# A change to a kernel

A Trainium2 kernel in raw Bass. Each change is traced through the code before it is run; then its result is given, and at the end why.

## The inputs

From the reference program:

~~~python
D_MODEL = 1024
BATCH = 1
SEQ = 128
DEPTH = 1
DEC_BATCH = 1
DEC_SEQ = 1024
PAST_LEN = 256
GRID_W = 64
GLA_HEADS = 4
GLA_DV = (D_MODEL // 2) // GLA_HEADS
GLA_DK = GLA_DV // 2
GLA_GATE_RANK = 16
GLA_GATE_NORM = 16.0
GLA_CHUNK = 64
HEAD_DIM = 64
ATT_HEADS = (D_MODEL // 2) // HEAD_DIM
KV_HEADS = ATT_HEADS // 4
Q_BLOCK = 128
ROPE_THETA = 10000.0
ROPE_AXIS_PAIRS = HEAD_DIM // 4
N_EXPERTS = 32
TOP_K = 4
EXPERT_FF = D_MODEL
SWIGLU_LIMIT = 7.0
SWIGLU_ALPHA = 1.702
RMS_EPS = 1e-6
SPLIT_SIZES = (GLA_HEADS * GLA_DK, GLA_HEADS * GLA_DK, GLA_HEADS * GLA_DV, GLA_HEADS * GLA_DV,
               GLA_GATE_RANK, GLA_GATE_RANK,
               ATT_HEADS * HEAD_DIM, KV_HEADS * HEAD_DIM, KV_HEADS * HEAD_DIM)
D_IN = sum(SPLIT_SIZES)
D_MIX = GLA_HEADS * GLA_DV + ATT_HEADS * HEAD_DIM
kernel_name = "hybrid_gla_gqa_moe_diffusion_step"
~~~

The reference program's inputs, by name, type and shape:

~~~text
x_prompt: float32 [1, 128, 1024]
x_sample: float32 [1, 1024, 1024]
c: float32 [1, 1024]
cache_k: float32 [1, 1, 256, 2, 64]
cache_v: float32 [1, 1, 256, 2, 64]
state_gla_fwd: float32 [1, 1, 4, 64, 128]
state_gla_bwd: float32 [1, 1, 4, 64, 128]
c_ctx: float32 [1024]
w_ada: float32 [1, 1024, 6144]
b_ada: float32 [1, 6144]
norm_mix: float32 [1, 1024]
w_in: float32 [1, 1024, 2336]
w_gate_f: float32 [1, 16, 256]
b_gate_f: float32 [1, 256]
w_gate_b: float32 [1, 16, 256]
b_gate_b: float32 [1, 256]
gla_norm: float32 [1, 128]
q_norm: float32 [1, 64]
k_norm: float32 [1, 64]
w_out: float32 [1, 1024, 1024]
norm_ffn: float32 [1, 1024]
w_router: float32 [1, 1024, 32]
b_router: float32 [1, 32]
w_gu: float32 [1, 32, 1024, 2048]
b_gu: float32 [1, 32, 2048]
w_down: float32 [1, 32, 1024, 1024]
b_down: float32 [1, 32, 1024]
final_norm: float32 [1024]
~~~

## The kernel

This version passes the check below. Parts that the changes do not touch are left out, as marked.

~~~python
import math
import itertools
import concourse.bass as bass
from concourse import mybir
from contextlib import ExitStack, contextmanager
P = 128
class Chain:
    def __init__(self, eng, sem):
        self.eng, self.sem, self.base, self.n = eng, sem, 0, 0
    def start(self, base=0):
        self.base, self.n = base, 0
    def link(self, ins):
# ... lines 13 to 15 left out
def trunk_kernel(nc, t_in, t_out):
# ... lines 17 to 30 left out
    NE = t_in["w_router"].shape[2]
# ... lines 32 to 34 left out
    H = 512
# ... lines 36 to 39 left out
    UNIT = 64
    CHUNKS = 12
# ... lines 42 to 44 left out
    BF = mybir.dt.bfloat16
# ... lines 46 to 62 left out
    with ctx:
        W = 53200
        AR = ctx.enter_context(nc.sbuf_tensor("arena", [P, W], F32))
# ... lines 66 to 131 left out
        identb = kept(P // 2).bitcast(BF)
        pickrow = kept(4 * UNIT // 2).bitcast(BF)
# ... lines 134 to 187 left out
        w_lo = [[ar(slot(p, c), 1024).bitcast(BF) for c in range(CHUNKS)] for p in range(2)]
        w_hi = [[ar(slot(p, c - 2) + 1024, 1024).bitcast(BF) for c in range(CHUNKS)] for p in range(2)]
        xg, xT = ar(0, H).bitcast(BF), ar(H, H).bitcast(BF)
# ... lines 191 to 221 left out
        tstart = kept(NE + 1).bitcast(I32)
# ... lines 223 to 226 left out
        def bank(b, n=H, off=0):
            return PS[:, b * H + off:b * H + off + n]
# ... lines 229 to 239 left out
        with stage("pads_out gate_w_in") as block:
# ... lines 241 to 278 left out
            def _(act):
# ... lines 280 to 296 left out
                act.dma_start(pickrow.bitcast(I32), t_in["bias_rows"]).then_inc(sem("norms_in"), 16)
# ... lines 298 to 334 left out
            def _(pool):
# ... lines 336 to 341 left out
                nc.gpsimd.tensor_copy(identb, ident).then_inc(sem("const_set"), 1)
# ... lines 343 to 1137 left out
        def bound(eng, e):
            return eng.value_load(tstart[0:1, ds(e, 1)], min_val=0, max_val=MAX_UNITS)
        def last_unit(eng, e):
            return eng.value_load(tlast[0:1, ds(e, 1)], min_val=0, max_val=MAX_UNITS)
# ... lines 1142 to 1195 left out
        with stage("") as block:
# ... lines 1197 to 1270 left out
            def _(pool):
# ... lines 1272 to 1366 left out
                T = pool.value_load(tstart[0:1, NE:NE + 1], min_val=0, max_val=MAX_UNITS)
# ... lines 1368 to 1379 left out
            def _(act):
# ... lines 1381 to 1445 left out
                def keep_x(j):
# ... lines 1447 to 1449 left out
                    nc.scalar.activation(xT, bank(B_X).bitcast(BF), ACT.Copy).then_inc(sem("xT_made"), 1)
# ... lines 1451 to 1468 left out
                def body(e, p, j, first, n):
# ... lines 1470 to 1483 left out
                    if opening(j):
                        act.wait_ge(sem("x_turned"), 3)
                        act.wait_ge(sem("used7"), 1)
                        nc.scalar.activation(xT, bank(B_X).bitcast(BF), ACT.Copy).then_inc(sem("xT_made"), 1)
# ... lines 1488 to 1496 left out
                T = act.value_load(tstart[0:1, NE:NE + 1], min_val=0, max_val=MAX_UNITS)
# ... lines 1498 to 1503 left out
            def _(dve):
# ... lines 1505 to 1579 left out
                def lo(e, p, c):
                    wait(dve, sem(f"hi_made{c}"), e + 1)
                    nc.vector.tensor_tensor(w_lo[p][c], raw[p][c], high(e, p, c), ALU.subtract).then_inc(sem(f"lo_made{c}"), 1)
# ... lines 1583 to 1615 left out
                own.link(nc.vector.memset(tstart[:, 0:1], 0))
                own.link(nc.vector.tensor_tensor_scan(tstartf, ones[:, 0:NE], ntl, 0.0, ALU.mult, ALU.add))
                nc.vector.tensor_copy(tstart[:, 1:NE + 1], tstartf).then_inc(sem("tiles_known"), 1)
# ... lines 1619 to 1656 left out
                T = dve.value_load(tstart[0:1, NE:NE + 1], min_val=0, max_val=MAX_UNITS)
# ... lines 1658 to 1679 left out
            def _(pe):
# ... lines 1681 to 1724 left out
                    wait(pe, sem("first_chosen"), b + 1)
                    for h in range(2):
                        last = nc.tensor.matmul(PS[64 * h:64 * h + 64, 3 * H:3 * H + 2], chosen, first_row, start=False,
                                                stop=(isinstance(b, int) and b == LATE))
                    last.then_inc(sem("first_summed"), 1)
                turn_mix(0)
                turn_mix(1)
                project(0, 0, 0)
                project(0, 1, 0)
                pe.wait_ge(sem("w_rt_in"), 16)
                def body(g, b=None):
                    b = g % 2 if b is None else b
                    project(g, 0, b)
                    if not isinstance(g, int) or g >= 2:
                        rank(g - 2)
                    turn_h2(g - 1)
                    if not isinstance(g, int) or g < LATE:
                        turn_mix(g + 1)
                    project(g, 1, b)
                    route(g - 1)
                    if not isinstance(g, int) or g >= 2:
                        first_sum(g - 2)
                body(1)
                body(2)
                with pe.Fori(0, (NT - 5) // 2) as i:
                    body(i * 2 + 3, 1)
                    body(i * 2 + 4, 0)
                body(LATE - 1)
                body(LATE)
                rank(LATE - 1)
                pe.wait_ge(sem("h2_half_made"), 1)
                pe.wait_ge(sem("h2T_made"), LATE)
                turn_half(0, "h2_half_transposed")
                pe.wait_ge(sem("h2_made"), NT)
                turn_half(1, "h2_transposed")
                pe.wait_ge(sem("h2T_half_made"), 1)
                pe.wait_ge(sem("top_made"), LATE)
                for j in range(KT):
                    if j == 4:
                        pe.wait_ge(sem("h2T_made"), NT)
                    last = nc.tensor.matmul(bank(6, NE), h2T[:, j * P:(j + 1) * P], w_rt[:, j, :], start=(j == 0), stop=(j == KT - 1))
                last.then_inc(sem("routed"), 1)
                first_sum(LATE - 1)
                rank(LATE)
                first_sum(LATE)
                pe.wait_ge(sem("entries_made"), NT)
                nc.tensor.matmul(bank(6, NE), ones, pickedsum, start=True, stop=True).then_inc(sem("counted"), 1)
                def turn_x(j):
                    wait(pe, sem("gathered"), j * 16 + 16)
                    to = bank(B_X).bitcast(BF)
                    for q in range(8):
                        last = nc.tensor.transpose(to[:, q * P:(q + 1) * P], xg[:, q * P:(q + 1) * P], identb)
                    last.then_inc(sem("x_turned"), 1)
                def turn_act(j):
                    wait(pe, sem("act_made"), j + 1)
                    for k in range(4):
                        last = nc.tensor.transpose(bank(B_ACT, P, k * P), uact[:, k * P:(k + 1) * P], ident)
                    last.then_inc(sem("act_turned"), 1)
                def bias(b, rows, first):
                    for g in range(2):
                        nc.tensor.matmul(bank(b)[group(g)], pickrow[:, (first + g) * UNIT:(first + g + 1) * UNIT], rows, start=True, stop=False)
                def product(b, parts, p, c, e1):
                    wait(pe, sem(f"lo_made{c}"), e1)
                    wh, wl = r3(high(e1 - 1, p, c), 2), r3(w_lo[p][c], 2)
                    for kk in range(2):
                        k = c % 4 * 2 + kk
                        cols = slice((k % 4) * P + (k // 4) * 64, (k % 4) * P + (k // 4) * 64 + 64)
                        for part, w in ((0, wh), (0, wl), (1, wh)):
                            for g in range(2):
                                last = nc.tensor.matmul(bank(b)[group(g)], parts[part][:, cols], w[:, kk, g * H:(g + 1) * H],
                                                        start=False, stop=(k == KT - 1 and part == 1))
                    last.then_inc(sem(f"used{c}"), 1)
                x_parts = (xT[:, 0:H], xT[:, H:2 * H])
                a_parts = (aT_hi, aT_lo)
                def down(j, p, e1):
                    wait(pe, sem("b_dn_in"), e1 * 16)
                    wait(pe, sem("y_made"), j + DELAY)
                    bias(B_Y, rows_dn, 0)
                    wait(pe, sem("alo_made"), j + 1)
                    for c in range(8, 12):
# ... lines 1805 to 1810 stand in the diff
                    if not opening(j):
                        wait(pe, sem("g_made"), j)
                    bias(B_GATE, rows_gu, 0)
                    wait(pe, sem("xT_made"), j + 1)
                    for c in range(4):
                        product(B_GATE, x_parts, p, c, e + 1)
                    if not opening(j):
                        turn_act(j - 1)
                        turn_x(j + 1)
                        wait(pe, sem("act_made"), j)
                    bias(B_UP, rows_gu, 2)
                    for c in range(4, 8):
                        product(B_UP, x_parts, p, c, e + 1)
                    if opening(j):
                        turn_x(j + 1)
                    if not opening(j):
                        down(j - 1, 1 - p if first else p, e if first else e + 1)
                expert_units(pe, body)
                T = pe.value_load(tstart[0:1, NE:NE + 1], min_val=0, max_val=MAX_UNITS)
                turn_act(T - 1)
                down(T - 1, 1, NE)
        with nc.Block() as block:
            @block.sync
            def _(sp):
                clear_past(sp)
        for s_ in past:
            nc.release_semaphore(s_)
def constants(NS, NT, NE, LISTW, HD, grid_w=64, theta=10000.0):
    import numpy as np
    out = {"ident": np.eye(P, dtype=np.float32)}
    col, row = np.arange(P)[None, :], np.arange(P)[:, None]
    out["upper"] = (col > row).astype(np.float32)
    see = np.stack([np.stack([row <= col] * 2, 1), np.stack([row >= col] * 2, 1)], 1)
    out["seen"] = see.astype(np.int32).reshape(P, 4 * P)
    out["keep"] = (np.arange(NT * P) % P != 0).astype(np.float32)
    token = row + P * np.arange(NT)[None, :]
    halves = np.stack([2 * token, 2 * token + 1], 2).reshape(P, 2 * NT)
    out["cond_sum"] = ((row % 32 == np.arange(2)[None, :]) | (row == 98)).astype(np.float32)
    out["tokid"] = np.concatenate([halves, 2 * NT * P + row], 1).astype(np.float32)
    out["expert_id"] = np.arange(NE, dtype=np.float32)
    rows = np.repeat((row // 3 == np.arange(4)[None, :]), 32, 1)
    out["bias_rows"] = np.where(rows, 0x3F803F80, 0).astype(np.int32)
    pads = np.zeros((NE * LISTW, 4), np.int32)
    pads[:, 0] = 2 * (NT * P + np.arange(NE * LISTW) % 64)
    pads[:, 2] = pads[:, 0] + 1
    out["list_pads"] = pads
    t = np.arange(NS * P)
    inv = (1.0 / (theta ** (np.arange(HD // 4, dtype=np.float32) / np.float32(HD // 4)))).astype(np.float32)
    ang = np.concatenate([(t // grid_w)[:, None].astype(np.float32) * inv, (t % grid_w)[:, None].astype(np.float32) * inv], 1)
    cos, sin = np.cos(ang).astype(np.float32), np.sin(ang).astype(np.float32)
    out["rope"] = np.concatenate([np.repeat(cos, 2, 1), np.stack([-sin, sin], 2).reshape(NS * P, HD)], 1).astype(np.float32)
    return {k: np.ascontiguousarray(v) for k, v in out.items()}
_INS = ["x_prompt", "x_sample", "c", "cache_k", "cache_v", "state_gla_fwd", "state_gla_bwd", "c_ctx", "w_ada", "b_ada",
        "norm_mix", "w_in", "w_gate_f", "b_gate_f", "w_gate_b", "b_gate_b", "gla_norm", "q_norm", "k_norm", "w_out",
        "norm_ffn", "w_router", "b_router", "w_gu", "b_gu", "w_down", "b_down", "final_norm"]
_OUTS = [("y_prompt", (1, 128, 1024)), ("y_sample", (1, 1024, 1024)), ("new_k", (1, 1, 128, 2, 64)),
         ("new_v", (1, 1, 128, 2, 64)), ("new_sf", (1, 1, 4, 64, 128)), ("new_sb", (1, 1, 4, 64, 128))]
def kernel(**inputs):
    import numpy as np
    import concourse.bacc as bacc
    from concourse.bass_utils import run_bass_kernel_spmd
    nc = bacc.Bacc("TRN2", target_bir_lowering=False, num_devices=1)
    arrays = {n: np.ascontiguousarray(inputs[n]) for n in _INS}
    arrays.update(constants(8, 9, 32, 1152, 64))
    t_in, t_out, given = {}, {}, {}
    for n, a in arrays.items():
        given[f"in_{n}"] = a
        t_in[n] = nc.dram_tensor(f"in_{n}", a.shape, mybir.dt.from_np(a.dtype), kind="ExternalInput").ap()
    for n, shape in _OUTS:
        t_out[n] = nc.dram_tensor(f"out_{n}", shape, mybir.dt.float32, kind="ExternalOutput").ap()
    trunk_kernel(nc, t_in, t_out)
    r = run_bass_kernel_spmd(nc, [given], core_ids=[0])
    return tuple(r.results[0][f"out_{n}"] for n, _ in _OUTS)
~~~

## The check

Each version is built for the chip and then run in the instruction-level simulator with its race detector on. The run must end, and the outputs must be finite and agree with the reference within bounds. A version can fail by a data race, a semaphore race, a deadlock, NaN or inf, wrong values, a read of memory that it has not written, or a refusal by the build. The simulator fills memory that was never written with NaN and refuses most reads of bytes that still belong to an earlier tile.

## Change 1, to the kernel above

~~~diff
--- before.py
+++ after.py
@@ -1805,6 +1805,10 @@
                         product(B_Y, a_parts, p, c, e1)
                 pe.wait_ge(sem("mix_gated"), NT)
                 turn_x(0)
+                sr = pe.shape_register(0)
+                T0 = pe.value_load(tstart[0:1, 1:2], min_val=1, max_val=8)
+                pe.move_shape([sr], [[(1, T0), (1, 1), (1, 1), (1, 1)]])
+                nc.tensor.matmul(bank(7).shape_from_register(sr), w_lo[0][0][:, 0:P], xT[:, 0:H].shape_from_register(sr), start=True, stop=True)
                 pe.wait_ge(sem("tiles_known"), 2)
                 def body(e, p, j, first):
                     wait(pe, sem("b_gu_in"), e * 16 + 16)
~~~

### Trace

1. The diff has one hunk, in the PE stream of the last stage, after `turn_x(0)` and before `pe.wait_ge(sem("tiles_known"), 2)`.
   - `sr = pe.shape_register(0)` makes a shape register.
   - `T0 = pe.value_load(tstart[0:1, 1:2], min_val=1, max_val=8)` reads one int32 of the kept buffer `tstart`.
   - `pe.move_shape(...)` sets a shape whose first pair is step 1, count T0.
   - The matmul reads `w_lo[0][0][:, 0:P]` and `xT[:, 0:H]` and writes PSUM bank 7 with `start=True, stop=True`.
   - No semaphore is added, moved or incremented.

2. Operand form. `w_lo[0][0]` is `ar(slot(0, 0), 1024).bitcast(BF)`, so its first 128 columns give a 128x128 bf16 stationary operand. `xT` is `ar(H, H).bitcast(BF)`, 1024 bf16 columns, of which `xT[:, 0:H]` is 512. Both are SBUF and the output is PSUM, the legal direction for TensorE. With T0 at most 8, output and moving operand stay inside one bank and inside `xT`. Whether a matmul accepts `shape_from_register`, and what the four pairs mean there, depends on the builder; the Trainium skill does not say. Nothing printed shows a refusal. This stays open as a risk.

3. Who writes `tstart[0:1, 1:2]`? The vector stream does: `nc.vector.memset(tstart[:, 0:1], 0)` covers column 0 only, and `nc.vector.tensor_copy(tstart[:, 1:NE + 1], tstartf).then_inc(sem("tiles_known"), 1)` writes column 1. Its completion is published through `tiles_known`, and the PE's wait for 2 follows the new load. Does an earlier PE wait imply it?
   - `entries_made` at NT precedes the `counted` matmul. The name suggests that the tile counts follow that count, but the lines that make `ntl` are left out.
   - `mix_gated` at NT has its producer left out.
   - `gathered` at 16, inside `turn_x(0)`, has its gather left out. Whether that gather waits for the counts cannot be read.
   So no printed line orders this load behind the copy. Depending on timing the load meets old bytes, unwritten bytes or the new value. A possible ordering through `gathered` cannot be excluded on the printed lines alone.

4. Who writes `xT` before the matmul? In the first unit, ACT writes it: `nc.scalar.activation(xT, bank(B_X).bitcast(BF), ACT.Copy).then_inc(sem("xT_made"), 1)`. The PE's ordinary first read is behind `wait(pe, sem("xT_made"), j + 1)` with j = 0, so `xT_made` must reach 1. That wait sits in `body`, after the new matmul.
   The ACT input is bank `B_X`, filled by the eight transposes of `turn_x(0)`. The last one carries `last.then_inc(sem("x_turned"), 1)`, and the new matmul comes after it in the PE stream.
   Could the increment hold ACT back until the new matmul has read? It is attached to the transpose, so ACT may go once that has raised `x_turned`, while the new matmul may still be unissued or streaming. The matmul has no increment, so no later wait can stand for its completion. Could ACT's write be ordered before the read instead? That needs a PE wait on `xT_made`, or one on something that follows it, and none stands between the transposes and the matmul. The Trainium skill's architecture page says engines run in parallel and synchronize only through semaphores. The pair (ACT write of `xT`, PE read of `xT`) is therefore unordered in both directions for the first unit. This does not depend on the left-out gather.

5. `w_lo[0][0]` likewise. Its writer is `nc.vector.tensor_tensor(w_lo[p][c], raw[p][c], high(e, p, c), ALU.subtract).then_inc(sem(f"lo_made{c}"), 1)` with p = 0, c = 0, e = 0. The normal reader waits with `wait(pe, sem(f"lo_made{c}"), e1)`, here `lo_made0` at 1, first called from `product` in `body`. The new read precedes that wait. This is a second pair whose read is ahead of its named wait, between VectorE and TensorE.

6. Bank 7. The names `B_X`, `B_GATE`, `B_UP`, `B_Y` and `B_ACT` have left-out values, so a conflict on bank 7 cannot be decided. Nothing printed reads the new product as a result.

7. A late T0 also opens the unwritten-memory outcome: if `tstart` still holds fill, the load falls outside 1..8. Whether those kept bytes were written earlier is not printed, so this is possible rather than certain. The later `tiles_known` wait does not repair reads already issued.

8. Weighing. The `xT` pair is shown on every schedule: its release, `x_turned`, is issued before the new read, and its closing wait, `xT_made`, comes after. The `w_lo` and `tstart` reads are also ahead of their named waits. A read of unwritten data and a refusal of the register-shaped matmul rank below, since both rest on lines or rules not seen. A data race is forecast.

Verdict before the run: it fails with a data race (chance of passing: 4 in 100).

### Result

The version failed with a data race.

~~~text
RaceCondition: Single-core race (core 0)
READ(arena) without proper synchronization with prior op WRITE(arena) which is DVE instruction #1008, but this READ is only synchronized with DVE instructions through #1002.
Prior Instruction I-6376 : DVE TensorCopy wait:S[own_e_3]>=123 out=[dt.int32@arena_set+53105:[[53200, 128], [1, 32]]] in=[dt.float32@arena_set+52657:[[53200, 128], [1, 32]]]  update:S[tiles_known_3]++1
Current Instruction I-7490 :  PE TensorLoad out=[R[PE_tmp_load_arena_7489]] in=[dt.int32@arena_set+53105:[[53200, 1], [1, 1]]] 
~~~

## Why change 1 failed

Another version passed the same check. Against the failing version:

~~~diff
--- before.py
+++ after.py
@@ -1805,11 +1805,11 @@
                         product(B_Y, a_parts, p, c, e1)
                 pe.wait_ge(sem("mix_gated"), NT)
                 turn_x(0)
+                pe.wait_ge(sem("tiles_known"), 2)
                 sr = pe.shape_register(0)
                 T0 = pe.value_load(tstart[0:1, 1:2], min_val=1, max_val=8)
                 pe.move_shape([sr], [[(1, T0), (1, 1), (1, 1), (1, 1)]])
-                nc.tensor.matmul(bank(7).shape_from_register(sr), w_lo[0][0][:, 0:P], xT[:, 0:H].shape_from_register(sr), start=True, stop=True)
-                pe.wait_ge(sem("tiles_known"), 2)
+                nc.tensor.matmul(bank(7, P).shape_from_register(sr), identb, pickrow[:, 0:P].shape_from_register(sr), start=True, stop=True)
                 def body(e, p, j, first):
                     wait(pe, sem("b_gu_in"), e * 16 + 16)
                     if not opening(j):
~~~

The message names a read of `tstart` column 1 by the PE (`I-7490`, `PE TensorLoad`, one int32 at `arena_set+53105`). It is not ordered after `I-6376`, the DVE copy of 32 int32 values per partition starting at that same offset. That copy is `nc.vector.tensor_copy(tstart[:, 1:NE + 1], tstartf).then_inc(sem("tiles_known"), 1)`. The change loads `tstart[0:1, 1:2]` before `pe.wait_ge(sem("tiles_known"), 2)`, the PE wait for that increment. The copy is DVE instruction #1008, while the PE's earlier waits order it only through #1002, six short.

The deciding rule behind the message: a read needs a semaphore path from another engine's prior write. The Trainium skill's architecture page agrees that engines synchronize only through semaphores.

Moving that wait above the load cures this pair. The passing version's matmul also swaps `w_lo[0][0]` and `xT` for `identb` and `pickrow`; `xT_made` is still waited on only later, and moving the `tiles_known` wait shows no order for the `xT` pair.

In the kernel before the change the PE read the printed `tstart` total only after the wait. On a chip the load could return old bytes as a matmul count, so harm is possible, though no chip run shows it.

The trace in hindsight. The forecast was right, but by a different leading pair: step 8 ranked the `xT` pair, while the message names `tstart`, which step 3 had raised and left undecided. Step 3's "A possible ordering through `gathered` cannot be excluded" rested on left-out lines; the result excludes it, since the PE was synchronized only through #1002. The load also comes first in program order, ahead of the matmul with the pairs of steps 4 and 5, which were not run to a report. The passing version lacks both pairs, since its operands are `identb` and `pickrow`. The step 2 doubt about `shape_from_register` is settled for the build by the passing version, which uses it on the output and the moving operand. Bank 7 in step 6 rested on left-out values. One sentence of step 4 is too broad: "no later wait can stand for its completion" is false in general, since matmuls complete in program order and the increment of a later one, such as `used0`, would cover it. The first such increment printed comes after the PE's `xT_made` wait, so the step's conclusion is untouched.

To carry over. When a register load is added to an engine's stream, find the semaphore that publishes the loaded bytes and check that this engine waits on it, or on something that follows it, before the load, then do the same for each operand of any instruction added with it.
